# A change to a kernel

A Trainium2 kernel in Tile. Each change is traced through the code before it is run; then its result is given, and at the end why.

## The reference

~~~python
import numpy as np
def setup_inputs():
    batch, heads, seq, dim = 8, 12, 512, 64
    depth = int(np.log2(seq))
    return {
        "Q": np.random.randn(batch, heads, seq, dim).astype(np.float32),
        "K": np.random.randn(batch, heads, seq, dim).astype(np.float32),
        "V": np.random.randn(batch, heads, seq, dim).astype(np.float32),
    }
def reference(Q: np.ndarray, K: np.ndarray, V: np.ndarray) -> np.ndarray:
    batch, heads, seq, dim = Q.shape
    scale = 1.0 / np.sqrt(dim)
    mask = np.zeros((seq, seq))
    for i in range(seq):
        mask[i, i] = 1
        parent = i
        while parent > 0:
            parent = (parent - 1) // 2
            mask[i, parent] = 1
    scores = np.einsum('bhqd,bhkd->bhqk', Q, K) * scale
    scores = scores + (1 - mask) * (-1e9)
    weights = np.exp(scores - np.max(scores, axis=-1, keepdims=True))
    weights = weights / (np.sum(weights, axis=-1, keepdims=True) + 1e-10)
    return np.einsum('bhqk,bhkd->bhqd', weights, V).astype(np.float32)
import numpy as _np_drawn
_drawn = setup_inputs
def setup_inputs():
    _np_drawn.random.seed(105976188)
    return _drawn()
~~~

## The kernel

This version passes the check below.

~~~python
from contextlib import ExitStack
import numpy as np
import ml_dtypes
import concourse.bass as bass
import concourse.tile as tile
from concourse import bass_utils, mybir
from concourse._compat import with_exitstack
CODE = 2048.0
CODE_ROWS = 40
NOUT = 22
BEHIND = 56
UNITS = (
    ("A", 0), ("B", 0), ("L", 3), ("L", 1), ("A", 3), ("B", 3),
    ("T", 0), ("T", 3), ("T", 2), ("T", 1),
    ("A", 2), ("B", 2), ("L", 0), ("L", 2), ("A", 1), ("B", 1),
)
ROWS = {"T": 0, "L": 32, "A": 64, "B": 96}
WUNITS = (
    ("A", 3), ("B", 3), ("L", 1), ("L", 3), ("A", 0), ("B", 0),
    ("T", 1), ("T", 3), ("T", 0), ("T", 2),
    ("A", 2), ("B", 2), ("L", 0), ("L", 2), ("A", 1), ("B", 1),
)
MIXED = {1: 0, 3: 1, 0: 2, 2: 3}
LEAVES = {3: 0, 0: 1, 2: 2, 1: 3}
TOP = 6
TILE2 = (0, 12, 10, 2)
WTILE2 = (2, 12, 10, 0)
SELF = (2, 3, 2, 3)
ORDER = (2, 0, 3, 1)
PLACE = (1, 3, 0, 2)
VTILE = ((0, 0), (1, 0), (2, 0), (1, 1), (2, 1))
WVTILE = ((0, 0), (1, 0), (1, 1), (2, 0), (2, 1))
def _psum_unit(u):
    return 9 * (u % 2) + u // 2
def _slot_layout(t):
    found = sorted((_psum_unit(u), ROWS[kind]) for u, (kind, s) in enumerate(UNITS) if s == t)
    return [r for _, r in found], [u for u, _ in found]
def _rows(kind, parity):
    if parity and kind in "AB":
        return 64 + "AB".index(kind) + 2 * np.arange(32)
    return ROWS[kind] + np.arange(32)
def _nodes(u0, units=UNITS, parity=False):
    return np.concatenate([4 * _rows(kind, parity) + t for kind, t in units[u0:u0 + 4]])
def _path(n):
    return [1.0 if c == "1" else -1.0 for c in bin(n + 1)[3:]]
def _mask_codes():
    k1 = np.zeros((64, 128), np.float32)
    q1 = np.zeros((64, 4, 128), np.float32)
    k2 = np.zeros((64, 128), np.float32)
    q2 = np.zeros((64, 4, 128), np.float32)
    k1w = np.zeros((64, 128), np.float32)
    k2w = np.zeros((64, 128), np.float32)
    def key(codes, row, bits, col, node):
        path = _path(node)
        assert len(path) <= bits
        codes[row:row + len(path), col] = np.array(path) * CODE
        codes[row + bits, col] = -len(path) * CODE
    def query(codes, row, bits, col, node):
        path = _path(node)[:bits]
        codes[(slice(row, row + len(path)),) + col] = path
        codes[(row + bits,) + col] = 1.0
    for c, node in enumerate(_nodes(TOP)):
        key(k1, 0, 7, c, node)
    for c, node in enumerate(_nodes(TOP, WUNITS)):
        key(k1w, 0, 7, c, node)
    for t in range(4):
        for c, node in enumerate(_nodes(TILE2[t])):
            key(k2, 10 * t, 9, c, node)
        for c, node in enumerate(_nodes(WTILE2[t], WUNITS, True)):
            key(k2w, 10 * t, 9, c, node)
        for p in range(128):
            node = 4 * p + t
            query(q1, 0, 7, (PLACE[t], p), node)
            if p >= 32:
                query(q2, 10 * (SELF[t] if p < 64 else t), 9, (PLACE[t], p), node)
    return np.concatenate([k1, q1.reshape(64, -1), k2, q2.reshape(64, -1), k1w, k2w], axis=1)
EYE = ((0, 1, 2), (2, 3, 2), (6, -2, -1), (0, 3, 2), (1, 2, 1))
def _eye_twice():
    return np.concatenate([np.eye(128, dtype=np.float32)] * 2, axis=1)
@with_exitstack
def kernel_body(
    ctx: ExitStack,
    tc: tile.TileContext,
    Q: bass.AP,
    K: bass.AP,
    V: bass.AP,
    out: bass.AP,
):
    nc = tc.nc
    B, H, S, D = Q.shape
    P = nc.NUM_PARTITIONS
    assert S == 512 and D == 64 and P == 128 and (B * H) % 4 == 0
    scale = float(1.0 / np.sqrt(D))
    NH = B * H
    NQ = NH // 4
    NP = 2 * NQ
    WIDE = 8
    KB, VB = 8, 16
    assert NH % VB == 0
    fp32 = mybir.dt.float32
    bf16 = mybir.dt.bfloat16
    int32 = mybir.dt.int32
    AF = mybir.ActivationFunctionType
    ALU = mybir.AluOpType
    Qr = Q.rearrange("b h (p t) d -> p (b h) (t d)", t=4)
    Kr = K.rearrange("b h (p t) d -> p (b h) (t d)", t=4)
    Qw, Kw = [
        x.rearrange("b (h2 hp) (r s) d -> (hp r) (b h2) (s d)", hp=2, s=8) for x in (Q, K)
    ]
    Vr = V.rearrange("b h (p t) d -> p (b h) (t d)", t=4)
    Or = out.rearrange("b h (p t) d -> p (b h) (t d)", t=4)
    perm_dram = nc.inline_tensor(_eye_twice().astype(ml_dtypes.bfloat16), name="tree_eye")
    code_dram = nc.inline_tensor(
        _mask_codes()[0:CODE_ROWS].astype(ml_dtypes.bfloat16), name="tree_codes"
    )
    ctx.enter_context(tc.manual_schedule())
    consts = ctx.enter_context(tc.tile_pool(name="consts", bufs=1))
    loads = ctx.enter_context(tc.tile_pool(name="loads", bufs=4))
    vloads = ctx.enter_context(tc.tile_pool(name="vloads", bufs=3))
    work = ctx.enter_context(tc.tile_pool(name="work", bufs=4))
    etpool = ctx.enter_context(tc.tile_pool(name="etpool", bufs=3))
    small = ctx.enter_context(tc.tile_pool(name="small", bufs=4))
    opool = ctx.enter_context(tc.tile_pool(name="opool", bufs=NOUT))
    psS = ctx.enter_context(tc.tile_pool(name="psS", bufs=1, space=bass.MemoryType.PSUM))
    psT = ctx.enter_context(tc.tile_pool(name="psT", bufs=1, space=bass.MemoryType.PSUM))
    psO = ctx.enter_context(tc.tile_pool(name="psO", bufs=1, space=bass.MemoryType.PSUM))
    ptile = consts.tile([P, 256], bf16)
    codes = consts.tile([P, 1536], bf16)
    first = {}
    for name, src in (("K", Kr), ("Q", Qr)):
        first[name] = consts.tile([P, 2, 4, D], fp32, name=f"first{name}")
    def first_load(eng, name, src):
        eng.dma_start(
            out=first[name][:, :, :, :].rearrange("p h t d -> p h (t d)"), in_=src[:, 0:2, :]
        )
    first_load(nc.sync, "K", Kr)
    nc.scalar.dma_start(out=ptile[:, :], in_=perm_dram.ap())
    first_load(nc.scalar, "Q", Qr)
    nc.sync.dma_start(out=codes[0:CODE_ROWS, :], in_=code_dram.ap())
    eye = ptile[:, 0:256]
    def eye_blocks(first, x, y):
        return bass.AP(
            eye.tensor, eye.offset + 32 * first,
            [list(eye.ap[0]), [32 * x, 2], [32 * y, 2], [1, 32]],
        )
    qperm, *perms = [eye_blocks(*e) for e in EYE]
    k1code = codes[:, 0:128]
    q1code = codes[:, 128:640]
    k2code = codes[:, 640:768]
    q2code = codes[:, 768:1280]
    k1wide = codes[:, 1280:1408]
    k2wide = codes[:, 1408:1536]
    idle = consts.tile([P, 512], bf16)
    nc.vector.memset(idle[:, :], 0.0)
    warm = small.tile([P, 1], fp32, name="warm")
    nc.vector.memset(warm[:, :], 0.0)
    nc.scalar.activation(out=warm[:, :], in_=warm[:, :], func=AF.Exp, scale=scale)
    nc.scalar.copy(out=codes[64:64 + CODE_ROWS, 0:1280], in_=codes[0:CODE_ROWS, 0:1280])
    NV = 2
    NE = 3
    vts, e2s = [], []
    for n in range(NE):
        e2_n = consts.tile([P, 2, 4, 128], bf16, name=f"e2_{n}")
        nc.vector.memset(e2_n[:, :, :, 0:32], 0.0)
        e2s.append(e2_n)
    for n in range(NV):
        vt_n = [
            consts.tile([P, VB, k, D + 2], bf16, name=f"vt{n}_{part}")
            for part, k in enumerate((1, 2, 2))
        ]
        for vt_part in vt_n:
            nc.vector.memset(vt_part[:, :, :, D:D + 1], 1.0)
        vts.append(vt_n)
    qsts, ksts, vsts = {}, {}, {}
    issued = {(name, h) for name in ("kst", "qst") for h in (0, 1)}
    qTs, kTs, kqs, obs, ets, ofs = {}, {}, {}, {}, {}, {}
    ktp = psT.tile([P, 32, 32], bf16, name="ktp")
    qtp = psT.tile([P, 32, 32], bf16, name="qtp")
    def load(kept, pool, name, size, src, h0, n):
        b = h0 // size
        issued.update((name, h) for h in range(h0, h0 + n))
        if b not in kept:
            kept[b] = pool.tile([P, size, 4, D], bf16, name=name)
        return nc.gpsimd.dma_start(
            out=kept[b][:, h0 % size:h0 % size + n, :, :].rearrange("p h t d -> p h (t d)"),
            in_=src[:, h0:h0 + n, :],
        )
    def load_qk(kept, name, narrow, wide, h0, n):
        if h0 < 2 * WIDE:
            return load(kept, loads, name, KB, narrow, h0, n)
        b = h0 // KB
        issued.update((name, h) for h in range(h0, h0 + n))
        if b not in kept:
            kept[b] = loads.tile([P, KB, 4, D], bf16, name=name)
        return nc.gpsimd.dma_start(
            out=kept[b][:, h0 % KB:h0 % KB + n, :, :].rearrange(
                "p (g x) t d -> p g (x t d)", x=2
            ),
            in_=wide[:, h0 // 2:(h0 + n) // 2, :],
        )
    def load_k(h0, n):
        return load_qk(ksts, "kst", Kr, Kw, h0, n)
    def load_q(h0, n):
        return load_qk(qsts, "qst", Qr, Qw, h0, n)
    def head(i, a):
        return 2 * i + a if i < WIDE else 4 * (i // 2) + i % 2 + 2 * a
    def load_v(h0, n):
        assert h0 + n <= VB
        issued.update((part, h) for part in ("upper", "even", "odd") for h in range(h0, h0 + n))
        return load(vsts, vloads, "vst", VB, Vr, h0, n)
    def load_rows(o, *names):
        if o not in vsts:
            vsts[o] = vloads.tile([P, VB, 4, D], bf16, name="vst")
        for name in names:
            p0, n, row, step = {"even": (0, 32, 64, 2), "odd": (32, 32, 65, 2), "upper": (64, 64, 0, 1)}[name]
            issued.update((name, h) for h in range(VB * o, VB * o + VB))
            nc.gpsimd.dma_start(
                out=vsts[o][p0:p0 + n, :, :, :].rearrange("p h t d -> p h (t d)"),
                in_=Vr[row:row + step * (n - 1) + 1:step, VB * o:VB * o + VB, :],
            )
    def needs(part, o, h0, h1, *names):
        assert all((name, VB * o + h) in issued for name in names for h in range(h0, h1)), (part, o)
        issued.update(("vt", part, VB * o + h) for h in range(h0, h1))
    def stepped(src, step):
        return bass.AP(
            src.tensor, src.offset, [list(src.ap[0]), list(src.ap[1]), [step * D, 2], [1, D]]
        )
    def spread(copy, o, part, h0, h1):
        vt, vst = vts[o % NV], vsts[o]
        if o:
            h = slice(h0, h1)
            if part in range(6, 10):
                needs(part, o, h0, h1, "upper")
                j = part - 6
                src = vst[64:96, h, WUNITS[TOP + j][1], :]
                dst = vt[0][32 * j:32 * j + 32, h, 0, 0:D]
            elif part == "M":
                needs(part, o, h0, h1, "upper", "even", "odd")
                src, dst = vst[:, h, 2:4, :], vt[2][:, h, :, 0:D]
            elif part == "X":
                assert all(("vt", "M", VB * o + k) in issued for k in range(h0, h1))
                needs(part, o, h0, h1, "upper")
                src, dst = vst[96:128, h, 0:2, :], vt[2][64:96, h, :, 0:D]
            elif part == "Y":
                needs(part, o, h0, h1, "even", "odd")
                src, dst = vst[0:64, h, 0:2, :], vt[1][64:128, h, :, 0:D]
            else:
                needs(part, o, h0, h1, "upper")
                q, slot = {"Z0": (0, 1), "Z1": (32, 3)}[part]
                src = stepped(vst[96:128, h, slot, :], -1)
                dst = vt[1][q:q + 32, h, :, 0:D]
        elif part < 4:
            needs(part, o, h0, h1, "upper")
            pair, slot, step = ((2, 0, 3), (2, 2, -1), (1, 3, -3), (1, 1, 1))[part]
            src = stepped(vst[32:64, h0:h1, slot, :], step)
            dst = vt[pair][32 * part:32 * part + 32, h0:h1, :, 0:D]
        elif part < 6:
            needs(part, o, h0, h1, "even", "odd")
            r = part - 4
            src = vst[64:128, h0:h1, r:3 + r:2, :]
            dst = vt[1 + r][64 * r:64 * r + 64, h0:h1, :, 0:D]
        else:
            needs(part, o, h0, h1, "upper")
            j = part - 6
            src = vst[0:32, h0:h1, UNITS[TOP + j][1], :]
            dst = vt[0][32 * j:32 * j + 32, h0:h1, 0, 0:D]
        if copy != nc.vector.tensor_copy:
            dst, src = dst.bitcast(int32), src.bitcast(int32)
        return copy(out=dst, in_=src)
    PARTS = ((0, 1, 2, 3, 4, 5, 6, 7, 8, 9), ("M", "X", "Y", "Z0", "Z1", 6, 7, 8, 9))
    def spread_top(o, h0=0, h1=VB):
        for part in range(6, 10):
            spread(nc.gpsimd.tensor_copy, o, part, h0, h1)
    def spread_pool(*pieces):
        for piece in pieces:
            spread(nc.gpsimd.tensor_copy, *piece)
    q1wide, q2wide = [q.rearrange("p (c u) -> p u c", u=2) for q in (q1code, q2code)]
    def transpose_one(dst, i, a, t, units, st, perm):
        step = units[1] - units[0]
        if units[2] - units[1] == step:
            dst = dst[64 * a:64 * a + 64, units[0]:units[3] + 1:step, :]
        else:
            gap = units[2] - units[0]
            dst = dst[64 * a:64 * a + 64, units[0]:units[0] + 2 * gap, :].rearrange(
                "p (x y) c -> p x y c", x=2
            )[:, :, 0:2, :]
        h = head(i, a)
        nc.tensor.transpose(out=dst, in_=st[h // KB][:, h % KB, t, :], identity=perm)
    def narrow_copy(i, k, src):
        src = bass.AP(src.tensor, src.offset, [list(src.ap[0]), [32, 8], [9 * 32, 2], [1, 32]])
        nc.vector.tensor_copy(
            out=kqs[i][:, k, 0:16, :].rearrange("p (x y) c -> p x y c", y=2), in_=src
        )
    def narrow_k(i):
        for t in range(4):
            for a in range(2):
                transpose_one(ktp, i, a, t, _slot_layout(t)[1], ksts, perms[t])
        kqs[i] = kq = work.tile([P, 2, 20, 32], bf16, name="kq")
        kTs[i] = kq[:, 0, 0:16, :]
        qTs[i] = kq[:, 1, 0:16, :].rearrange("p (t u) c -> p t (u c)", t=4)
        narrow_copy(i, 0, ktp)
    def narrow_q(i):
        for x, t in enumerate(ORDER):
            for a in range(2):
                transpose_one(
                    qtp, i, a, t, [2 * x, 2 * x + 1, 2 * x + 9, 2 * x + 10], qsts, qperm,
                )
        narrow_copy(i, 1, qtp)
    def columns(src, first, *dims):
        src = src[:, first:first + 1]
        return bass.AP(src.tensor, src.offset, [list(src.ap[0])] + [list(d) for d in dims])
    def slots(st, i):
        return st[2 * i // KB].rearrange("p (g x) t d -> p g (x t) d", x=2)
    def wide_k(i):
        kp = ktp.rearrange("p u c -> p (u c)")
        st = slots(ksts, i)
        for u in range(2):
            for t in range(4):
                mixed = 64 * MIXED[t] + 32 * u
                leaves = 512 + 64 * LEAVES[t] + 32 * u
                for a in range(2):
                    nc.tensor.transpose(
                        out=columns(
                            kp[64 * a:64 * a + 64, :], mixed, (256, 2), (leaves - mixed, 2), (1, 32)
                        ),
                        in_=st[:, 2 * i % KB // 2 + a, 4 * u + t, :],
                        identity=ptile[:, 0:128],
                    )
        kk = work.tile([P, 2, 20, 32], bf16, name="kq")
        flat = kk.rearrange("p b u c -> p (b u c)")
        for b in range(2):
            kTs[i + b] = kk[:, b, :, :]
        nc.vector.tensor_copy(
            out=columns(flat, 32 * TOP, (640, 2), (32, 4), (2, 16), (1, 2)),
            in_=columns(kp, 0, (256, 2), (64, 4), (1, 16), (32, 2)),
        )
        nc.vector.tensor_copy(
            out=columns(flat, 64, (320, 4), (32, 2), (2, 16), (1, 2)),
            in_=columns(kp, 16, (128, 4), (64, 2), (1, 16), (32, 2)),
        )
        nc.vector.tensor_copy(
            out=columns(flat, 0, (320, 4), (128, 2), (1, 64)),
            in_=columns(kp, 512, (128, 4), (64, 2), (1, 64)),
        )
    def wide_q(i):
        qp = qtp.rearrange("p u c -> p (u c)")
        halves = qp.rearrange("p (b c) -> p b c", b=2)
        st = slots(qsts, i)
        for u in range(2):
            for x, t in enumerate(ORDER):
                c = 256 * u + 64 * x
                for a in range(2):
                    nc.tensor.transpose(
                        out=halves[64 * a:64 * a + 64, :, c:c + 64],
                        in_=st[:, 2 * i % KB // 2 + a, 4 * u + t, :],
                        identity=ptile[:, 0:128],
                    )
        qq = work.tile([P, 2, 20, 32], bf16, name="kq")
        for b in range(2):
            qTs[i + b] = qq[:, b, 0:16, :].rearrange("p (t u) c -> p t (u c)", t=4)
        nc.vector.tensor_copy(
            out=qq[:, :, 0:16, :].rearrange("p b u c -> p b (u c)"), in_=halves
        )
    def turn(name, i):
        heads = [head(i + b, a) for b in range(2 if i >= WIDE else 1) for a in range(2)]
        assert all((name, h) in issued for h in heads), (name, i)
        {"kst": (narrow_k, wide_k), "qst": (narrow_q, wide_q)}[name][i >= WIDE](i)
        return i + (2 if i >= WIDE else 1)
    def keys(i, a, u):
        return kTs[i][64 * a:64 * a + 64, u:u + 4, :].rearrange("p u c -> p (u c)")
    def scores1(i):
        sp = psS.tile([P, 2, 512], fp32, name="s1")
        for a in range(2):
            nc.tensor.matmul(
                out=sp[:, a, :],
                lhsT=(k1code if i < WIDE else k1wide)[64 * a:64 * a + CODE_ROWS, :],
                rhs=(q1code[64 * a:64 * a + CODE_ROWS, :] if i < WIDE
                     else q1wide[64 * a:64 * a + CODE_ROWS, :, :]),
                start=True, stop=False,
            )
        for a in range(2):
            nc.tensor.matmul(
                out=sp[:, a, :], lhsT=keys(i, a, TOP),
                rhs=qTs[i][64 * a:64 * a + 64, :, :].rearrange("p t c -> p (t c)"),
                start=False, stop=True,
            )
        et = etpool.tile([P, 2, 4, 128], bf16, name="e1")
        nc.scalar.activation(
            out=et[:, :, :, :].rearrange("p a t c -> p (a t c)"),
            in_=sp[:, :, :].rearrange("p a c -> p (a c)"),
            func=AF.Exp, scale=scale,
        ) if i < WIDE else nc.scalar.activation(
            out=et[:, :, :, :].rearrange("p a t (r u) -> p a (t r) u", u=2),
            in_=sp[:, :, :].rearrange("p a (u c) -> p a c u", u=2),
            func=AF.Exp, scale=scale,
        )
        ets[i] = et
    def scores2_wide(i):
        sp = psS.tile([P, 2, 4, 128], fp32, name="s2")
        flat = sp[:, :, :, :].rearrange("p a t c -> p a (t c)").rearrange(
            "p a (u c) -> p a u c", u=2
        )
        qT = qTs[i].rearrange("p t c -> p (t c)").rearrange("p (u c) -> p u c", u=2)
        for a in range(2):
            nc.tensor.matmul(
                out=flat[:, a, :, :].rearrange("p u (t c) -> p u t c", t=4)[:, :, :, 16:64],
                lhsT=k2wide[64 * a:64 * a + CODE_ROWS, :],
                rhs=q2wide[64 * a:64 * a + CODE_ROWS, :, :].rearrange(
                    "p u (t c) -> p u t c", t=4
                )[:, :, :, 16:64],
                start=True, stop=False,
            )
        for t, lo, hi in ((2, 16, 96), (0, 96, 128), (3, 144, 224), (1, 224, 256)):
            for a in range(2):
                nc.tensor.matmul(
                    out=flat[:, a, :, lo:hi], lhsT=keys(i, a, WTILE2[t]),
                    rhs=qT[64 * a:64 * a + 64, :, lo:hi], start=False, stop=t == 1,
                    skip_group_check=t in (2, 3),
                )
        for a in range(2):
            nc.scalar.activation(
                out=e2s[i % NE][:, a, :, 32:128].rearrange("p t (r u) -> p t r u", u=2),
                in_=flat[:, a, :, :].rearrange("p u (t r) -> p t r u", t=4)[:, :, 16:64, :],
                func=AF.Exp, scale=scale,
            )
    def scores2(i):
        if i >= WIDE:
            return scores2_wide(i)
        sp = psS.tile([P, 2, 4, 128], fp32, name="s2")
        flat = sp[:, :, :, :].rearrange("p a t c -> p a (t c)")
        for a in range(2):
            nc.tensor.matmul(
                out=sp[:, a, :, 32:128], lhsT=k2code[64 * a:64 * a + CODE_ROWS, :],
                rhs=q2code[64 * a:64 * a + CODE_ROWS, :].rearrange(
                    "p (t c) -> p t c", t=4
                )[:, :, 32:128],
                start=True, stop=False,
            )
        for t, lo, hi in ((2, 32, 192), (0, 192, 256), (3, 288, 448), (1, 448, 512)):
            for a in range(2):
                nc.tensor.matmul(
                    out=flat[:, a, lo:hi], lhsT=keys(i, a, TILE2[t]),
                    rhs=qTs[i][64 * a:64 * a + 64, :, :].rearrange("p t c -> p (t c)")[:, lo:hi],
                    start=False, stop=t == 1, skip_group_check=t in (2, 3),
                )
        nc.scalar.activation(
            out=e2s[i % NE][:, :, :, 32:128].rearrange("p a t c -> p (a t) c"),
            in_=sp[:, :, :, 32:128].rearrange("p a t c -> p (a t) c"),
            func=AF.Exp, scale=scale,
        )
    def values(i):
        if i < NP - 1:
            obs[i] = ob = psO.tile([P, 2, 512], fp32, name="ob")
        else:
            obs[i] = ob = psS.tile([P, 2, 512], fp32, name="s1")
        e1, e2, vt = ets[i], e2s[i % NE], vts[(head(i, 0) // VB) % NV]
        vtile = VTILE if i < WIDE else WVTILE
        assert all(("vt", n, head(i, a)) in issued for n in PARTS[i >= WIDE] for a in range(2))
        def product(e, a, t, tile_v, lo=0, hi=128, **flags):
            nc.tensor.matmul(
                out=ob[lo:hi, a, 65 * t:65 * t + 65],
                lhsT=e[:, a, PLACE[t], lo:hi],
                rhs=vt[vtile[tile_v][0]][:, head(i, a) % VB, vtile[tile_v][1], 0:D + 1],
                **flags,
            )
        def halves(a):
            for t in (0, 1):
                product(e2, a, t, 1 + SELF[t], 0, 64, start=False, stop=t == 1)
                product(e2, a, t, 1 + t, 64, 128, start=False, stop=t == 1)
        for a in range(2):
            for t in range(4):
                product(e1, a, t, 0, start=t == 0, stop=False)
            for t in (2, 3):
                product(e2, a, t, 1 + t, start=False, stop=False)
            if i == NP - 1:
                halves(a)
        if i < NP - 1:
            for a in range(2):
                halves(a)
    def norm(i):
        q, r = divmod(i, 2)
        if r == 0:
            ofs[q] = opool.tile([P, 4, 4, D], fp32, name="of")
        o4 = obs[i][:, :, 0:260].rearrange("p a (t c) -> p a t c", c=D + 1)
        rec = small.tile([P, 2, 4, 1], fp32, name="rec")
        for a, n in ((0, 2),) if i < NP - 1 else ((0, 1), (1, 1)):
            nc.vector.reciprocal(out=rec[:, a:a + n, :, :], in_=o4[:, a:a + n, :, D:D + 1])
            nc.vector.tensor_tensor(
                out=ofs[q][:, head(i, a) % 4:head(i, a + n - 1) % 4 + 1:head(i, 1) - head(i, 0), :, :],
                in0=o4[:, a:a + n, :, 0:D],
                in1=rec[:, a:a + n, :, :].to_broadcast([P, n, 4, D]),
                op=ALU.mult,
            )
    def store(eng, q, h0=0, n=4, step=1):
        return eng.dma_start(
            out=Or[:, 4 * q + h0:4 * q + h0 + step * (n - 1) + 1:step, :],
            in_=ofs[q][:, h0:h0 + step * (n - 1) + 1:step, :, :].rearrange(
                "p h t d -> p h (t d)"
            ),
        )
    APART, APART_AT, APART_ROWS, FEW_ROWS = 19, 41, 60, 12
    def store_rows(eng, q, h0, *bounds):
        for p0, p1 in zip(bounds, bounds[1:]):
            eng.dma_start(
                out=Or[p0:p1, 4 * q + h0:4 * q + h0 + 2, :],
                in_=ofs[q][p0:p1, h0:h0 + 2, :, :].rearrange("p h t d -> p h (t d)"),
            )
    def store_apart():
        store_rows(nc.sync, APART, 0, 0, APART_ROWS, P)
    def pool_program():
        ops = [
            (load_k, 2, 2), (load_q, 2, 2), (load_v, 0, 4), (load_v, 4, 4),
            (load_k, 4, 2), (load_k, 6, 2), (load_q, 4, 2), (load_k, 8, 4),
            (load_q, 6, 2), (load_q, 8, 4), (load_v, 8, 8), (load_k, 12, 4),
            (load_q, 12, 4), (load_k, 16, 4), (load_rows, 1, "upper"),
            (load_q, 16, 4), (load_rows, 1, "even"), (load_k, 20, 4), (load_rows, 1, "odd"),
            (load_q, 20, 4), (load_k, 24, 8), (load_q, 24, 4), (load_rows, 2, "upper"),
            (load_q, 28, 4), (load_k, 32, 4), (load_rows, 2, "even", "odd"),
            (load_q, 32, 8), (load_k, 36, 4), (load_rows, 3, "upper"),
            (load_k, 40, 8), (load_rows, 3, "even", "odd"),
            (load_q, 40, 8), (spread_top, 2, 0, 16), (spread_top, 3, 0, 4), (load_q, 48, 4),
            (spread_top, 3, 4, 8), (load_k, 48, 8), (load_q, 52, 4), (spread_top, 3, 8, 12),
            (load_rows, 4, "upper"), (spread_top, 3, 12, 16),
        ]
        loaded, stored = 72, 0
        for h in range(56, NH, KB):
            top = [(spread_top, h // VB + 0)] if h % VB == 8 and 4 <= h // VB + 0 < NH // VB else []
            ops += [(load_k, h, KB)] + top + [(load_q, h, KB)]
            while loaded < min(h + 32, NH):
                names = ("even", "odd") if loaded % VB else ("upper",)
                ops.append((load_rows, loaded // VB) + names)
                loaded += KB
            if top:
                o = h // VB
                ops.append((spread_pool, (o, "X", 0, 16), (o, "Z1", 8, 16)))
            while 4 * stored + 4 + BEHIND <= h + KB:
                ops.append((store, nc.gpsimd, stored))
                stored += 1
        for q in range(stored, NQ - 2):
            if q == APART:
                ops.append((store_rows, nc.gpsimd, q, 2, 0, FEW_ROWS, P))
            else:
                ops.append((store, nc.gpsimd, q))
        return ops
    def ready(op, i):
        f, args = op[0], op[1:]
        if f in (load_k, load_q):
            return 2 * (i + 3) >= args[0] + args[1] - 4 * KB
        if f is load_v:
            return True
        if f is load_rows:
            return 2 * i >= VB * (args[0] - 2)
        if f is spread_pool:
            return 2 * i >= VB * (args[0][0] + 1 - NV) + 6
        if f is spread_top:
            return 2 * i >= VB * (args[0] + 1 - NV)
        return 2 * i >= 4 * (args[1] + 1)
    BY_VECTOR = {
        0: [(0, 2, 0, 8), (0, 7, 0, 4), (0, 1, 0, 8), (0, 6, 0, 8), (0, 3, 0, 8), (0, 9, 0, 8)],
        1: [(0, 0, 4, 8)],
        2: [(0, 7, 4, 16), (0, 4, 8, 12)],
        3: [(0, 5, 8, 16), (0, 2, 8, 16), (0, 3, 8, 16)],
        4: [(0, 0, 8, 16)],
        5: [(0, 9, 12, 16)],
        6: [(0, 4, 12, 16)],
        7: [(1, "M", 0, 8), (1, "Y", 0, 8), (1, 7, 0, 8)],
        8: [(1, "X", 0, 8), (1, 8, 0, 8), (1, 9, 0, 8)],
        9: [(1, "M", 8, 16)],
        10: [(1, "Y", 8, 16), (1, 7, 8, 16)],
        11: [(1, "X", 8, 16), (1, 8, 8, 16)],
        12: [(2, "M", 0, 8)],
        14: [(2, "M", 8, 16), (2, "X", 0, 8)],
        15: [(2, "Y", 0, 8)],
        16: [(2, "Y", 8, 16), (2, "X", 8, 16)],
        18: [(3, "M", 0, 8)],
        20: [(3, "M", 8, 16)],
        21: [(3, "X", 0, 8)],
        22: [(3, "Y", 0, 8)],
        23: [(3, "X", 8, 16)],
        24: [(3, "Y", 8, 16)],
    }
    BY_SCALAR = {
        0: [(0, 8, 0, 8), (0, 5, 0, 8), (0, 0, 0, 4), (0, 4, 0, 8)],
        3: [(0, 8, 8, 16), (0, 6, 8, 16)],
        4: [(0, 9, 8, 12), (0, 1, 8, 16)],
        6: [(1, 6, 0, 8)],
        7: [(1, "Z0", 0, 8)],
        8: [(1, "Z1", 0, 8)],
        9: [(1, 6, 8, 16)],
        10: [(1, "Z0", 8, 16)],
        11: [(1, "Z1", 8, 16)],
        12: [(1, 9, 8, 16)],
        13: [(2, "Z0", 0, 8)],
        14: [(2, "Z0", 8, 16)],
        15: [(2, "Z1", 0, 8)],
        16: [(2, "Z1", 8, 16)],
        19: [(3, "Z0", 0, 8)],
        20: [(3, "Z0", 8, 16)],
        22: [(3, "Z1", 0, 8)],
        23: [(3, "Z1", 8, 16)],
    }
    STEADY_VECTOR = {0: [("M", 0, 8)], 2: [("M", 8, 16)], 4: [("Y", 0, 8)], 6: [("Y", 8, 16)]}
    STEADY_SCALAR = {1: [("Z0", 0, 8)], 3: [("Z0", 8, 16)], 5: [("Z1", 0, 8)]}
    def spread_by(copy, table, steady, i):
        o, j = divmod(i, 8)
        todo = table.get(i, [])
        if 4 <= o + 1 < NH // VB:
            todo = todo + [(o + 1,) + piece for piece in steady.get(j, [])]
        for args in todo:
            spread(copy, *args)
    program = pool_program()
    def pool(i):
        while program and ready(program[0], i):
            op = program.pop(0)
            op[0](*op[1:])
    def spin(name, n):
        pool, shape = (psS, [P, 2, 512]) if name == "s1" else (psO, [P, 2, 512])
        tile = pool.tile(shape, fp32, name=name)
        for _ in range(n):
            nc.tensor.matmul(
                out=tile[:, 0, :], lhsT=idle[:, 0:128], rhs=idle[:, :], start=True, stop=True
            )
    spin("s1", 9)
    for kept, name, src in ((ksts, "kst", "K"), (qsts, "qst", "Q")):
        kept[0] = loads.tile([P, KB, 4, D], bf16, name=name)
        nc.vector.tensor_copy(out=kept[0][:, 0:2, :, :], in_=first[src][:, :, :, :])
    FIRST = ['KSQ', 'SXKQXDVAKQ', 'SVKQ', 'SKQAV', 'KSVXQA', 'SAKQVDW', 'SKDVQ', 'SVD', 'SVDKQX']
    pool(-1)
    kdone, qdone = turn("kst", 0), turn("qst", 0)
    valued = False
    for i in range(NP + 1):
        steps = FIRST[i] if i < len(FIRST) else "SVK" if i % 2 else "SVQ"
        for step in steps:
            if step == "S" and i < NP:
                scores1(i)
                scores2(i)
            if step == "V" and i >= 1:
                values(i - 1)
                norm(i - 1)
                valued = True
            if step == "K" and kdone < NP:
                kdone = turn("kst", kdone)
            if step == "Q" and qdone < NP:
                qdone = turn("qst", qdone)
            if step == "W":
                nc.scalar.copy(
                    out=codes[64:64 + CODE_ROWS, 1280:1536], in_=codes[0:CODE_ROWS, 1280:1536]
                )
            if step == "X":
                spin("s1" if valued else "ob", 2)
            if step == "D":
                spread_by(nc.vector.tensor_copy, BY_VECTOR, STEADY_VECTOR, i)
            if step == "A":
                spread_by(nc.scalar.copy, BY_SCALAR, STEADY_SCALAR, i)
        if "D" not in steps:
            spread_by(nc.vector.tensor_copy, BY_VECTOR, STEADY_VECTOR, i)
        if "A" not in steps:
            spread_by(nc.scalar.copy, BY_SCALAR, STEADY_SCALAR, i)
        pool(i)
        if i == APART_AT:
            store_apart()
        if i >= NP - 3 and i < NP:
            store(nc.sync, (i - 1) // 2, (i - 1) % 2, 2, 2)
    assert not program
    store(nc.sync, NQ - 1, 1, 1)
    store(nc.scalar, NQ - 1, 3, 1)
_INS = ['Q', 'K', 'V']
_OUTS = [((8, 12, 512, 64), 'float32')]
def kernel(**inputs):
    import numpy as _np
    import concourse.bacc as _bacc
    import concourse.tile as _tile
    from concourse import mybir as _mybir
    from concourse.bass_utils import run_bass_kernel_spmd as _run
    nc = _bacc.Bacc("TRN2", target_bir_lowering=False, num_devices=1)
    arrays, args = {}, []
    for name in _INS:
        a = _np.ascontiguousarray(inputs[name])
        if a.dtype.kind in "iu":
            a = a.astype(_np.int64)
        arrays[f"in_{name}_dram"] = a
        args.append(nc.dram_tensor(f"in_{name}_dram", a.shape, _mybir.dt.from_np(a.dtype), kind="ExternalInput").ap())
    for i, (shape, dtype) in enumerate(_OUTS):
        dt = _mybir.dt.from_np(_np.dtype(dtype))
        args.append(nc.dram_tensor(f"out_{i}_dram", shape, dt, kind="ExternalOutput").ap())
    with _tile.TileContext(nc) as tc:
        kernel_body(tc, *args)
    r = _run(nc, [arrays], core_ids=[0])
    got = tuple(r.results[0][f"out_{i}_dram"] for i in range(len(_OUTS)))
    return got[0]
~~~

## The check

Each version is built for the chip and then run in the instruction-level simulator with its race detector on. The run must end, and the outputs must be finite and agree with the reference within bounds. A version can fail by a data race, a semaphore race, a deadlock, NaN or inf, wrong values, a read of memory that it has not written, or a refusal by the build. The simulator fills memory that was never written with NaN and refuses most reads of bytes that still belong to an earlier tile. Tile gives a tile its slot at its first write; tiles of one tag take their slots in the order in which the code first writes them, while other ready work may be reordered; a deadlock over slots is found when the kernel is built.

## Change 1, to the kernel above

~~~diff
--- before.py
+++ after.py
@@ -7,6 +7,7 @@
 from concourse._compat import with_exitstack
 CODE = 2048.0
 CODE_ROWS = 40
+E2 = 320
 NOUT = 22
 BEHIND = 56
 UNITS = (
@@ -150,6 +151,7 @@
     q2code = codes[:, 768:1280]
     k1wide = codes[:, 1280:1408]
     k2wide = codes[:, 1408:1536]
+    q2far = consts.tile([P, 384], bf16)
     idle = consts.tile([P, 512], bf16)
     nc.vector.memset(idle[:, :], 0.0)
     warm = small.tile([P, 1], fp32, name="warm")
@@ -160,8 +162,10 @@
     NE = 3
     vts, e2s = [], []
     for n in range(NE):
-        e2_n = consts.tile([P, 2, 4, 128], bf16, name=f"e2_{n}")
-        nc.vector.memset(e2_n[:, :, :, 0:32], 0.0)
+        e2_n = consts.tile([P, 4, E2], bf16, name=f"e2_{n}")
+        nc.vector.memset(e2_n[:, :, 0:32], 0.0)
+        nc.vector.memset(e2_n[:, :, 64:128], 0.0)
+        nc.vector.memset(e2_n[:, :, 192:224], 0.0)
         e2s.append(e2_n)
     for n in range(NV):
         vt_n = [
@@ -274,7 +278,7 @@
     def spread_pool(*pieces):
         for piece in pieces:
             spread(nc.gpsimd.tensor_copy, *piece)
-    q1wide, q2wide = [q.rearrange("p (c u) -> p u c", u=2) for q in (q1code, q2code)]
+    q1wide = q1code.rearrange("p (c u) -> p u c", u=2)
     def transpose_one(dst, i, a, t, units, st, perm):
         step = units[1] - units[0]
         if units[2] - units[1] == step:
@@ -395,34 +399,39 @@
             func=AF.Exp, scale=scale,
         )
         ets[i] = et
+    def exp2(i, cols):
+        e2 = e2s[i % NE]
+        for first, n, to in ((32, 96, 224), (96, 32, 32), (128, 64, 128)):
+            dst = e2[:, :, to:to + n]
+            nc.scalar.activation(
+                out=dst if i < WIDE else dst.rearrange("p x (r u) -> p x r u", u=2),
+                in_=cols(first, n), func=AF.Exp, scale=scale,
+            )
     def scores2_wide(i):
         sp = psS.tile([P, 2, 4, 128], fp32, name="s2")
-        flat = sp[:, :, :, :].rearrange("p a t c -> p a (t c)").rearrange(
-            "p a (u c) -> p a u c", u=2
-        )
+        flat = sp[:, :, :, :].rearrange("p a t c -> p a (t c)")
+        half = flat.rearrange("p a (x u c) -> p a x u c", x=2, u=2)
         qT = qTs[i].rearrange("p t c -> p (t c)").rearrange("p (u c) -> p u c", u=2)
         for a in range(2):
             nc.tensor.matmul(
-                out=flat[:, a, :, :].rearrange("p u (t c) -> p u t c", t=4)[:, :, :, 16:64],
+                out=flat[:, a, :].rearrange("p (y c) -> p y c", c=64)[:, :, 16:64],
                 lhsT=k2wide[64 * a:64 * a + CODE_ROWS, :],
-                rhs=q2wide[64 * a:64 * a + CODE_ROWS, :, :].rearrange(
-                    "p u (t c) -> p u t c", t=4
-                )[:, :, :, 16:64],
+                rhs=q2far[64 * a:64 * a + CODE_ROWS, :],
                 start=True, stop=False,
             )
         for t, lo, hi in ((2, 16, 96), (0, 96, 128), (3, 144, 224), (1, 224, 256)):
             for a in range(2):
                 nc.tensor.matmul(
-                    out=flat[:, a, :, lo:hi], lhsT=keys(i, a, WTILE2[t]),
+                    out=half[:, a, lo // 128, :, lo % 128:lo % 128 + hi - lo],
+                    lhsT=keys(i, a, WTILE2[t]),
                     rhs=qT[64 * a:64 * a + 64, :, lo:hi], start=False, stop=t == 1,
                     skip_group_check=t in (2, 3),
                 )
-        for a in range(2):
-            nc.scalar.activation(
-                out=e2s[i % NE][:, a, :, 32:128].rearrange("p t (r u) -> p t r u", u=2),
-                in_=flat[:, a, :, :].rearrange("p u (t r) -> p t r u", t=4)[:, :, 16:64, :],
-                func=AF.Exp, scale=scale,
-            )
+        units = sp.rearrange("p a t c -> p (a t c)").rearrange("p (x u c) -> p x c u", x=4, u=2)
+        wide = {32: 16, 96: 80, 128: 96}
+        def cols(first, n):
+            return units[:, :, wide[first]:wide[first] + n // 2, :]
+        exp2(i, cols)
     def scores2(i):
         if i >= WIDE:
             return scores2_wide(i)
@@ -443,11 +452,9 @@
                     rhs=qTs[i][64 * a:64 * a + 64, :, :].rearrange("p t c -> p (t c)")[:, lo:hi],
                     start=False, stop=t == 1, skip_group_check=t in (2, 3),
                 )
-        nc.scalar.activation(
-            out=e2s[i % NE][:, :, :, 32:128].rearrange("p a t c -> p (a t) c"),
-            in_=sp[:, :, :, 32:128].rearrange("p a t c -> p (a t) c"),
-            func=AF.Exp, scale=scale,
-        )
+        units = sp.rearrange("p a t c -> p (a t c)").rearrange("p (x c) -> p x c", x=4)
+        narrow = {32: 32, 96: 160, 128: 192}
+        exp2(i, lambda first, n: units[:, :, narrow[first]:narrow[first] + n])
     def values(i):
         if i < NP - 1:
             obs[i] = ob = psO.tile([P, 2, 512], fp32, name="ob")
@@ -456,27 +463,32 @@
         e1, e2, vt = ets[i], e2s[i % NE], vts[(head(i, 0) // VB) % NV]
         vtile = VTILE if i < WIDE else WVTILE
         assert all(("vt", n, head(i, a)) in issued for n in PARTS[i >= WIDE] for a in range(2))
-        def product(e, a, t, tile_v, lo=0, hi=128, **flags):
+        def product(lhsT, a, t, tile_v, **flags):
             nc.tensor.matmul(
-                out=ob[lo:hi, a, 65 * t:65 * t + 65],
-                lhsT=e[:, a, PLACE[t], lo:hi],
+                out=ob[:, a, 65 * t:65 * t + 65], lhsT=lhsT,
                 rhs=vt[vtile[tile_v][0]][:, head(i, a) % VB, vtile[tile_v][1], 0:D + 1],
                 **flags,
             )
-        def halves(a):
-            for t in (0, 1):
-                product(e2, a, t, 1 + SELF[t], 0, 64, start=False, stop=t == 1)
-                product(e2, a, t, 1 + t, 64, 128, start=False, stop=t == 1)
-        for a in range(2):
+        def first_tile(a):
             for t in range(4):
-                product(e1, a, t, 0, start=t == 0, stop=False)
-            for t in (2, 3):
-                product(e2, a, t, 1 + t, start=False, stop=False)
-            if i == NP - 1:
-                halves(a)
-        if i < NP - 1:
+                product(e1[:, a, PLACE[t], :], a, t, 0, start=t == 0, stop=False)
+        def second_tiles(a):
+            for t, at, tile_v in (
+                (2, 192, 2), (3, 192, 3), (0, 0, SELF[0]), (0, 64, 0), (1, 0, SELF[1]), (1, 64, 1)
+            ):
+                product(
+                    e2[:, 2 * a + PLACE[t] // 2, at:at + 128], a, t, 1 + tile_v,
+                    start=False, stop=(t, at) == (1, 64),
+                )
+        if i == NP - 1:
             for a in range(2):
-                halves(a)
+                first_tile(a)
+                second_tiles(a)
+        else:
+            for a in range(2):
+                first_tile(a)
+            for a in range(2):
+                second_tiles(a)
     def norm(i):
         q, r = divmod(i, 2)
         if r == 0:
@@ -646,6 +658,14 @@
                 nc.scalar.copy(
                     out=codes[64:64 + CODE_ROWS, 1280:1536], in_=codes[0:CODE_ROWS, 1280:1536]
                 )
+                for p0 in (0, 64):
+                    for u in range(2):
+                        nc.scalar.copy(
+                            out=q2far.rearrange("p (x u y c) -> p x u y c", x=2, u=2, y=2)[
+                                p0:p0 + CODE_ROWS, :, u, :, :],
+                            in_=q2code.rearrange("p (x y c u) -> p x u y c", x=2, y=2, u=2)[
+                                p0:p0 + CODE_ROWS, :, u, :, 16:64],
+                        )
             if step == "X":
                 spin("s1" if valued else "ob", 2)
             if step == "D":
~~~

### Trace

1. The hunks in order.
 - `E2 = 320` is a new constant.
 - `q2far` is a new consts tile, [128, 384] bf16.
 - `e2_n` goes from [P,2,4,128] to [P,4,320], with three memsets where there was one.
 - `q2wide` is dropped.
 - `exp2` is new: three ACT writes into e2 from s2's two banks.
 - `scores2_wide` gets a new column order in s2 and reads `q2far`.
 - `scores2` keeps its matmuls; its activation becomes `exp2`.
 - `values`: 64-row halves become 128-row products from shifted windows of e2, into ob.
 - Step "W" gains four ACT copies into `q2far`.

2. Is every e2 byte that is read also written? The memsets cover 0:32, 64:128 and 192:224. `exp2` covers `to` = 224 (n 96, so 224:320), 32 (32:64) and 128 (128:192). The union is 0:320 with no overlap, so later exps never touch the zeros. The reads are `at:at+128` with at = 192, 0, 64, giving 192:320, 0:128 and 64:192. All lie inside the written span, and `e2s[i % NE]` keeps its zeros for the whole run.

3. Do the narrow windows mean the right queries? `PLACE = (1,3,0,2)` puts t=2 and t=0 in pair 0, t=3 and t=1 in pair 1. `x = 2*a + PLACE[t]//2` gives 0, 0, 1, 1 for t = 2, 0, 3, 1 at a=0, and 2, 2, 3, 3 at a=1. `units` splits the 1024 s2 columns by 256, the same x.
 - narrow[32] = 32:128 is t=2, p = 32..127. It lands at 224:320, so window 192:320 has 32 zeros and then p = 32..127 in place.
 - narrow[96] = 160:192 is t=0, p = 32..63. It lands at 32:64, and window 0:128 holds it at rows 32..63 with zeros elsewhere.
 - narrow[128] = 192:256 is t=0, p = 64..127. It lands at 128:192, and window 64:192 has it at rows 64..127.

4. Do the V tiles match the keys? Scores for t=2 run over columns 32:192 with `TILE2[2]`, so t=0's p = 32..63 use tile 2. The new entry `(0, 0, SELF[0])` has SELF[0] = 2, and `product` receives 1+2. Entry `(0, 64, 0)` receives 1+0, the keys of columns 192:256. For t=1, SELF[1] = 3 goes with columns 288:448, and 448:512 with tile 1. These are the V operands the removed `halves` used; the other half of the rows gets a zero contribution now.

5. Could a zero weight meet NaN in V? Each product already contracted all 128 V rows of those tiles, and the retained assert over `PARTS` requires every piece for both heads. `0:D + 1` includes the ones column, set at the start. The V operands are finite, so zero times them is zero.

6. Wide layout in PSUM. `half` has column a*512 + 256x + 128u + c. qT has 256 columns per u, made of 64*place + r, with p = 2r + u. Run `(2,16,96)`: pair 0, c 16:96, so place 0 r 16..63 and place 1 r 0..31. `(0,96,128)`: pair 0, c 96:128, place 1 r 32..63. `(3,144,224)`: 144//128 = 1, c 16:96. `(1,224,256)`: pair 1, c 96:128. Every range stays in its 128-column block, and rhs [2, n] matches out [2, n].

7. Wide codes. The out view `(y c)` with c=64 sliced 16:64 is [8, 48] = 384 columns, y ordered (x, u, y). `q2far` is (x u y c) with c = 48, also 384. Its source `(x y c u)` of `q2code` takes place 2x+y and p = 2c+u, c in 16:64. Both copy sides are [40, 2, 2, 48]. An out with more dims than the moving operand has a printed counterpart in `wide_k`, where a [2,2,32] out meets a 128-column identity. The output stays in one 2 KiB bank per a.

8. What about c 64:80, which the code matmul does not write? The Trainium skill's PSUM page says a `first_mm` matmul clears bits across the bank and a later write overwrites where the bit is clear. So t=2's matmul in pair 0 and t=3's in pair 1 overwrite there; nothing reads it, since wide[96] starts at 80.

9. Wide exp reads. `units` as `p x c u` gives [4, n/2, 2]: 16:64 (48 pairs, p = 32..127), 80:96 (16 pairs, p = 32..63 of the second place), 96:128 (32 pairs, p = 64..127). The destination `(r u)` restores p = 2r + u, so step 3's windows hold for both modes. Every value read carries code plus key product.

10. When is `q2far` written? "W" stands in FIRST[5]; `scores2_wide` first runs at i = 8. Rows 0:40 and 64:104 of codes come from the DMA and the earlier ACT copy of columns 0:1280, which includes `q2code` (768:1280). The matmuls read exactly rows 64a to 64a+40. Tile orders copy before matmul through the named tile.

11. Accumulation in `values`. For each a, `start=t == 0` of `first_tile` clears that bank on all four quadrants; the next e1 products overwrite their own 65 columns, and all second products add. `stop` falls only on (1, 64), the last one for that bank, in both branches. The last pair uses s1 with the same order within each bank.

12. Reuse of e2 and s2: three ACT reads of s2 now precede the next s2 write, and three writes to e2 follow the products of i-3. These are accesses to named tiles under Tile's tracking, with values(i-1) after scores(i) and NE = 3. The order gives no cycle: values(i-3) is issued before scores(i).

13. Space in bytes per partition: opool 90112, loads 32768, vloads 24576, work 10240, e1 6144, small 256, consts 512+3072+4096+1024+7680+21120+768 = 38272. The total is 202368, against about 212992 usable; 10624 remain.

14. Nothing followed above reaches a failure. The riskiest new access is the wide code matmul's permuted `q2far` against the `(x u y c)` order of s2, and the matching copy `q2code.rearrange("p (x y c u) -> p x u y c", ...)` closes it. The forecast is that the version passes, with a small remainder for a builder rule that the printed lines do not show.

Verdict before the run: it passes the check (chance of passing: 93 in 100).

### Result

The version passed the check.

## Why change 1 passed

A near version read memory that it had not written, or went out of bounds:

~~~text
RuntimeError: Attempt to read data for sbuf tensor codes_88 (id: 7) accessed memory that's partially uninitialized
~~~

From that version to this one:

~~~diff
--- before.py
+++ after.py
@@ -659,11 +659,11 @@
                     out=codes[64:64 + CODE_ROWS, 1280:1536], in_=codes[0:CODE_ROWS, 1280:1536]
                 )
-                for u in range(2):
-                    for x in range(2):
+                for p0 in (0, 64):
+                    for u in range(2):
                         nc.scalar.copy(
                             out=q2far.rearrange("p (x u y c) -> p x u y c", x=2, u=2, y=2)[
-                                0:104, x, u, :, :],
+                                p0:p0 + CODE_ROWS, :, u, :, :],
                             in_=q2code.rearrange("p (x y c u) -> p x u y c", x=2, y=2, u=2)[
-                                0:104, x, u, :, 16:64],
+                                p0:p0 + CODE_ROWS, :, u, :, 16:64],
                         )
             if step == "X":
~~~

The easiest place to break was the fill of `q2far`. Its source, `codes`, is only partly written. The DMA fills `codes[0:CODE_ROWS, :]`, rows 0 to 39. The early ACT copy fills `codes[64:64 + CODE_ROWS, 0:1280]`, rows 64 to 103, which includes `q2code` at columns 768:1280. No printed line writes rows 40 to 63.

The passing version copies only `p0:p0 + CODE_ROWS` for `p0` in `(0, 64)`, exactly the written rows. The wide matmul reads `q2far[64 * a:64 * a + CODE_ROWS, :]`, the same rows again.

The near version copied `0:104` in one access, so it also read rows 40 to 63. Its message names the tensor, `codes_88`, and says "partially uninitialized". The rule comes from the check: a version can fail by a read of memory that it has not written. Those 24 rows would have reached only rows of `q2far` that no printed matmul uses, but the read itself stopped the run.

The rest of the change holds because the memsets and `exp2` cover all 320 columns of each e2 block. The windows at 0, 64 and 192 then put zeros in every row that must get no contribution.

The trace in hindsight. Step 10 decided it: it compared the written rows of `codes`, 0:40 and 64:104, with what the matmuls read. It did not spell out the slice `p0:p0 + CODE_ROWS` of the copies, the line the near version's failure turns on. Step 14 named the permuted order of `q2far` as the riskiest access; the near run shows the row range was a real risk too. Recounted, the 384 columns, the windows, the `PLACE` pairs and the 202368 bytes agree with the code. The pass settles, for build and simulator, the doubt in step 7 about an output with more dims than its moving operand, and the zero-weight question in step 5. No chip run is shown.

To carry over. When a copy replaces a strided view of a constant tile filled only in row bands, compare the copy's partition range with each writer's rows, including the gap between bands, even if no later consumer uses the gap.
